# A change to a kernel

A Trainium2 kernel in Tile for eight cores. Each change is traced through the code before it is run; then its result is given, and at the end why.

## The inputs

From the reference program:

~~~python
D_MODEL = 2048
BATCH = 1
SEQ = 512
DEPTH = 1
GRID_W = 64
CTX_LEN = 256
CHUNK = 128
ROWS_PER_CHUNK = CHUNK // GRID_W
MIX_W = D_MODEL
A_WIDTH = MIX_W // 2
A_HEADS = 8
A_HEAD_DIM = A_WIDTH // A_HEADS
B_WIDTH = MIX_W - A_WIDTH
B_HEADS = 4
B_DV = B_WIDTH // B_HEADS
B_DK = B_DV // 2
B_KEY_W = B_HEADS * B_DK
GATE_RANK = 16
GATE_TAU = 16.0
FFN_HIDDEN = -(-8 * D_MODEL // (3 * 256)) * 256
P_IN = 2 * A_WIDTH + 2 * B_KEY_W + 2 * B_WIDTH + 2 * GATE_RANK
EPS = 1e-6
kernel_name = 'hybrid_gmlp_gla_prefix_dit'
_drawn_inputs = setup_float32
def setup_float32(seed: int = 0) -> dict:
    key = jax.random.key(0)
    ks = iter(jax.random.split(key, 32))
    f32 = jnp.float32
    def nrm(shape, scale=1.0):
        return jax.random.normal(next(ks), shape, f32) * scale
    def gain(shape):
        return 1.0 + nrm(shape, 0.05)
    L = DEPTH
    return {
        'x': nrm((BATCH, SEQ, D_MODEL)),
        'c': nrm((BATCH, D_MODEL)),
        'ctx': nrm((BATCH, CTX_LEN, D_MODEL)),
        'c_ctx': nrm((D_MODEL,)),
        'w_mod': nrm((L, D_MODEL, 6 * D_MODEL), 0.5 * D_MODEL ** -0.5),
        'b_mod': nrm((L, 6 * D_MODEL), 0.01),
        'g_pre_mix': gain((L, D_MODEL)),
        'g_post_mix': gain((L, D_MODEL)),
        'g_pre_ffn': gain((L, D_MODEL)),
        'g_post_ffn': gain((L, D_MODEL)),
        'w_in': nrm((L, D_MODEL, P_IN), D_MODEL ** -0.5),
        'gmlp_ln_g': gain((L, A_WIDTH)),
        'gmlp_ln_b': nrm((L, A_WIDTH), 0.01),
        'gmlp_ws': nrm((L, A_HEADS, CHUNK, CHUNK), CHUNK ** -0.5),
        'gmlp_bs': gain((L, A_HEADS, CHUNK)),
        'gla_wd2_fwd': nrm((L, GATE_RANK, B_KEY_W), GATE_RANK ** -0.5),
        'gla_bd_fwd': nrm((L, B_KEY_W), 0.1),
        'gla_wd2_bwd': nrm((L, GATE_RANK, B_KEY_W), GATE_RANK ** -0.5),
        'gla_bd_bwd': nrm((L, B_KEY_W), 0.1),
        'gla_out_g': gain((L, B_WIDTH)),
        'w_out': nrm((L, MIX_W, D_MODEL), MIX_W ** -0.5),
        'w_ffn_in': nrm((L, D_MODEL, 2 * FFN_HIDDEN), D_MODEL ** -0.5),
        'w_ffn_out': nrm((L, FFN_HIDDEN, D_MODEL), FFN_HIDDEN ** -0.5),
    }
def setup_float32(seed=0):
    import zlib
    import numpy as np
    out = dict(_drawn_inputs(seed))
    spreads = {}
    factors = {'ctx': 2.773,
     'c_ctx': 4.233,
     'b_mod': 3.519,
     'g_post_mix': 3.499,
     'g_pre_ffn': 2.853,
     'g_post_ffn': 3.79,
     'gmlp_ln_g': 6.208,
     'gmlp_ln_b': 64.0,
     'gmlp_bs': 6.447,
     'gla_wd2_fwd': 3.473,
     'gla_bd_fwd': 8.0,
     'gla_wd2_bwd': 2.837,
     'gla_bd_bwd': 8.0,
     'gla_out_g': 6.951}
    for name, (base, spread) in spreads.items():
        noise = np.random.default_rng([zlib.crc32(name.encode()), seed]).standard_normal(out[name].shape)
        drawn = base * np.exp(spread * noise) if base else spread * noise
        out[name] = __import__('jax').numpy.asarray(drawn.astype(out[name].dtype))
    for name, factor in factors.items():
        out[name] = (out[name] * factor).astype(out[name].dtype)
    return out
def setup_inputs():
    return {k: jnp.asarray(v).astype(jnp.bfloat16) for k, v in setup_float32(0).items()}
~~~

## The kernel

This version passes the check below.

~~~python
import numpy as np
import concourse.bass as bass
from concourse import mybir
BF = mybir.dt.bfloat16
F32 = mybir.dt.float32
AF = mybir.ActivationFunctionType
OP = mybir.AluOpType
ORDERED = {mybir.EngineType.Activation, mybir.EngineType.SP, mybir.EngineType.Pool, mybir.EngineType.PE}
RG = [list(range(8))]
D = 2048
KT = 16
EPS = 1e-6
CLAMP = 38.0
HID = 704
DBG = {}
def input_shard_spec():
    return {"w_ffn_out": (None, ("core_a", "core_b", "hbm"), None)}
def _decay_tables():
    t = np.arange(128)
    tabs = np.zeros((128, 2, 640), np.float32)
    for d in range(2):
        def span(lo, hi):
            return ((t >= lo) & (t < hi)).astype(np.float32)
        for i in range(128):
            if d == 0:
                a = span(i + 1, 64) if i < 64 else span(64, i + 1)
                s = (i // 64) * 64
                b = span(i + 1, s + 32) if i < s + 32 else span(s + 32, i + 1)
                iq, ik = span(0, i + 1), span(i + 1, 128)
                m = (i // 32) * 32 + 16
                dd = span(m, i + 1) if i >= m else -span(i + 1, m)
            else:
                a = span(64, i) if i >= 64 else span(i, 64)
                s = (i // 64) * 64
                b = span(s + 32, i) if i >= s + 32 else span(i, s + 32)
                iq, ik = span(i, 128), span(0, i)
                m = (i // 32) * 32 + 16
                dd = span(i, m) if i < m else -span(m, i)
            tabs[:, d, i] = a
            tabs[:, d, 128 + i] = b
            tabs[:, d, 256 + i] = iq
            tabs[:, d, 384 + i] = ik
            tabs[:, d, 512 + i] = dd
    return tabs / 16.0
def _consts():
    ident = np.eye(128, dtype=np.float32)
    j = np.arange(128)[:, None]
    i = np.arange(128)[None, :]
    maskf = (j <= i).astype(np.float32)
    maskb = (j >= i).astype(np.float32)
    sel = np.zeros((128, 8, 128), np.float32)
    for R in range(8):
        for a in range(16):
            for g in range(8):
                sel[16 * R + a, g, 8 * a + g] = 1.0
    tot = np.full((128, 1), 1.0 / 16.0, np.float32)
    pad = np.zeros((128, 1), np.float32)
    rep = np.zeros((128, 128), np.float32)
    e5 = np.zeros((128, 128), np.float32)
    for p in range(32):
        rep[p, np.arange(128) % 32 == p] = 1.0
    for m in range(4):
        e5[m, 32 * m:32 * m + 32] = 1.0
    e5[4, 64:96] = 1.0
    return np.concatenate(
        [ident, rep, e5, _decay_tables().reshape(128, -1), tot, pad,
         maskf, maskb, sel.reshape(128, -1)], axis=1)
C_ID, C_REP, C_E5, C_TAB = 0, 128, 256, 384
C_TOT = C_TAB + 1280
C_MF = C_TOT + 2
C_SEL = C_MF + 256
C_W = C_SEL + 1024
class Mem:
    def __init__(self, pool):
        self.pool, self.n = pool, 0
    def at(self, off, shape, dt, name):
        return self.pool.tile(list(shape), dt, name=name, tag=name, offset=off)
def kernel(tc, ins, outs):
    import ml_dtypes
    nc = tc.nc
    out = outs[0]
    bf = ml_dtypes.bfloat16
    ctab = nc.inline_tensor(_consts().astype(bf), name="ctab")
    gm = np.zeros((128, 256), np.float32)
    for p in range(128):
        gm[p, 0:128][np.arange(128) // 8 == p // 8] = 1.0
    for p in range(8):
        gm[p, 128:256][np.arange(128) % 8 == p] = 1.0
    gtab = nc.inline_tensor(gm, name="gtab")
    ps_tab = np.zeros((8, 8, 128), np.float32)
    for r in range(8):
        ps_tab[r, [2 * (r // 2), 2 * (r // 2) + 1], :] = 1.0
    pstab = nc.inline_tensor(ps_tab.astype(bf), name="pstab")
    pid = nc.sync.partition_id()
    dma = nc.sync.dma_start
    with tc.sbuf_pool(name="small", bufs=1) as sm, tc.sbuf_pool(name="big", bufs=1) as bigp, \
            tc.psum_pool(name="psum", bufs=8) as pp, tc.manual_schedule(engines=ORDERED):
        def ps(shape, dt=F32):
            return pp.tile(list(shape), dt, name="ps", tag="ps")
        def t(shape, dt, name, bufs=None):
            if bufs:
                return sm.tile(list(shape), dt, name=name, tag=name, bufs=bufs)
            return sm.tile(list(shape), dt, name=name, tag=name)
        big = Mem(bigp)
        mm = nc.tensor.matmul
        R1 = 0
        R2 = R1 + 22528
        R3 = R2 + 22528
        R4 = R3 + 24576
        R5 = R4 + 32768
        R6 = R5 + 40960
        R7 = R6 + 16384
        wm2 = big.at(R4, [128, 4, KT, 256], BF, "wm2")
        xT = big.at(R3, [128, KT, 768], BF, "xT")
        win = big.at(R2, [128, KT, 544], BF, "win")
        wug = big.at(R7, [128, KT, 256], BF, "wug")
        wm1 = [[big.at(R5 + 8192 * kh + 4096 * m, [128, 8, 256], BF, "wm1%d%d" % (kh, m)) for m in range(2)] for kh in range(2)]
        xg = [big.at(R5 + 16384 + 6144 * q, [128, 8, 4, 96], BF, "xg%d" % q) for q in range(4)]
        xown = big.at(R1, [96, D], BF, "xown")
        junk = big.at(R1 + 4096, [96, 1024], BF, "junk")
        junk2 = big.at(R1 + 6144, [96, 1024], BF, "junk2")
        azs = [big.at(R1 + 8192 + 2048 * i, [128, 2, 256], F32, "az%d" % i) for i in range(3)]
        dT = big.at(R1 + 14336, [128, 768], BF, "dT")
        xsb = [big.at(R1 + 15872 + 768 * q, [128, 4, 96], BF, "xsb%d" % q) for q in range(4)]
        cst = t([128, C_W], BF, "cst")
        gcst = t([128, 256], F32, "gcst")
        gmat, rep8 = gcst[:, 0:128], gcst[0:8, 128:256]
        rows = t([40, 128], BF, "rows")
        rowb = t([8, 128], BF, "rowb")
        ident = cst[:, C_ID:C_ID + 128]
        tabs = cst[:, C_TAB:C_TAB + 1280].rearrange("p (d m) -> p d m", d=2)
        wmod = ins["w_mod"]
        bmod = ins["b_mod"]
        xd, cd = ins["x"], ins["ctx"]
        wi = ins["w_in"]
        W_D, W_K, W_VV, W_V, W_Q = 0, 32, 160, 288, 416
        def ldw(dst0, n, src, parts=1):
            kn = KT // parts
            for p in range(parts):
                dma(out=win[:, kn * p:kn * p + kn, dst0:dst0 + n], in_=wi[0, 128 * kn * p:128 * kn * (p + 1), src].rearrange("(k p) c -> p k c", p=128))
        def ldm(kh, m):
            dma(out=wm1[kh][m][:], in_=wmod[0, 1024 * kh:1024 * kh + 1024, bass.ds(pid * 256 + 2048 * m, 256)].rearrange("(k p) c -> p k c", p=128))
        dma(out=xown[0:64, :], in_=xd[0, bass.ds(pid * 64, 64), :])
        dma(out=xown[64:96, :], in_=cd[0, bass.ds(pid * 32, 32), :])
        dma(out=rows[0:16, :], in_=ins["c"][0, :].rearrange("(k p) -> k p", p=128))
        dma(out=rows[16:32, :], in_=ins["c_ctx"][:].rearrange("(k p) -> k p", p=128))
        dma(out=cst[:, 0:384], in_=ctab[:, 0:384])
        ldm(0, 0)
        ldm(0, 1)
        for m in (0, 1):
            dma(out=rowb[2 * m:2 * m + 2, :], in_=bmod[0, bass.ds(pid * 256 + 2048 * m, 256)].rearrange("(h p) -> h p", p=128))
        dma(out=rowb[4:6, :], in_=ins["g_pre_mix"][0, bass.ds(pid * 256, 256)].rearrange("(h p) -> h p", p=128))
        dma(out=rowb[6:7, :], in_=ins["gla_out_g"][:, bass.ds(pid * 128, 128)])
        dma(out=rowb[7:8, :], in_=ins["gmlp_ln_g"][:, bass.ds(pid * 128, 128)])
        ldm(1, 0)
        ldm(1, 1)
        ldw(W_D, 32, slice(5120, 5152))
        wd2s = t([32, 256], BF, "wd2s")
        nc.vector.memset(wd2s[:], 0.0)
        dma(out=wd2s[0:16, 0:128], in_=ins["gla_wd2_fwd"][0, :, bass.ds((pid // 2) * 128, 128)])
        dma(out=wd2s[16:32, 128:256], in_=ins["gla_wd2_bwd"][0, :, bass.ds((pid // 2) * 128, 128)])
        bd = t([1, 256], BF, "bd")
        dma(out=bd[:, 0:128], in_=ins["gla_bd_fwd"][:, bass.ds((pid // 2) * 128, 128)])
        dma(out=bd[:, 128:256], in_=ins["gla_bd_bwd"][:, bass.ds((pid // 2) * 128, 128)])
        ws = t([128, 128], BF, "ws")
        lbrow = t([1, 128], BF, "lbrow")
        bs = t([1, 128], BF, "bs")
        psel = t([8, 128], BF, "psel")
        b2r = t([5, 256], BF, "b2r")
        nc.vector.memset(b2r[:], 1.0)
        g4r = t([4, 256], BF, "g4r")
        nc.vector.memset(g4r[:], 1.0)
        xres = t([128, 4, 256], BF, "xres")
        wout = t([128, 2, D], BF, "wout")
        modT = t([128, 8, 8], F32, "modT")
        mpar = t([128, 4, 256], F32, "mpar")
        ssall = t([8, 512], BF, "ssall")
        eps_t = t([128, 1], F32, "eps_t")
        nc.vector.memset(eps_t[:], EPS)
        half_t = t([128, 4], F32, "half_t")
        nc.vector.memset(half_t[:], -0.5)
        ones_t = t([128, 128], BF, "ones_t")
        nc.vector.memset(ones_t[:], 1.0)
        ones = ones_t[:]
        def rsqrt(dst, src, n=1):
            nc.gpsimd.tensor_tensor(out=dst, in0=src, in1=half_t[0:src.shape[0], 0:n], op=OP.pow)
        c1 = tc.collective(replica_groups=RG, shared_outs=[modT[:], mpar[:], ssall[:]] + [q[:] for q in xg], sems=7)
        cc = c1.__enter__()
        s_mod, s_mp, s_ss = cc.sems[0:3]
        s_x = cc.sems[3:7]
        lnexp = lambda: nc.scalar.preload_act_table_set("natural_log_exp_and_others")
        lnexp()
        ss = t([96, 2], F32, "ss")
        nc.scalar.activation(junk[:], xown[:, 0:1024], AF.Square, accum_out=ss[:, 0:1])
        nc.vector.tensor_tensor_reduce(out=junk2[:], in0=xown[:, 1024:2048], in1=xown[:, 1024:2048], scale=1.0, scalar=0.0, op0=OP.mult, op1=OP.add, accum_out=ss[:, 1:2])
        ms = t([96, 1], F32, "ms")
        nc.vector.tensor_tensor(out=ms[:], in0=ss[:, 0:1], in1=ss[:, 1:2], op=OP.add)
        rs = t([96, 1], F32, "rs")
        nc.scalar.activation(rs[:], ms[:], AF.Ln, scale=1.0 / D, bias=eps_t[0:96, :])
        nc.scalar.activation(rs[:], rs[:], AF.Exp, scale=-0.5)
        diag = t([96, 96], BF, "diag")
        nc.vector.tensor_scalar(out=diag[:], in0=ident[0:96, 0:96], scalar1=rs[:], scalar2=None, op0=OP.mult)
        qA = [big.at(R6 + 512 * d, [128, 4, 64], BF, "qA%d" % d) for d in range(2)]
        qB = [big.at(R6 + 1024 + 512 * d, [128, 4, 2, 32], BF, "qB%d" % d) for d in range(2)]
        kA = [big.at(R6 + 2048 + 1024 * d, [128, 4, 128], BF, "kA%d" % d) for d in range(2)]
        kB = [big.at(R6 + 4096 + 2048 * d, [128, 4, 2, 128], BF, "kB%d" % d) for d in range(2)]
        kD = [big.at(R6 + 8192 + 4096 * d, [128, 4, 4, 128], BF, "kD%d" % d) for d in range(2)]
        pcr = ps([128, 32], BF)
        nc.tensor.transpose(pcr[:], rows[0:32, :], ident[0:32, 0:32])
        cs = t([128, 2, KT], BF, "cs")
        nc.scalar.activation(cs[:].rearrange("p c k -> p (c k)"), pcr[:], AF.Silu)
        lnexp()
        crep = t([128, KT, 32], BF, "crep")
        xch = []
        for q in range(4):
            px = ps([128, 4, 96])
            for k in range(4):
                mm(px[:, k, :], lhsT=xown[:, 128 * (4 * q + k):128 * (4 * q + k) + 128], rhs=diag[:], start=True, stop=True)
            if q % 2 == 0:
                nc.vector.tensor_copy(xsb[q][:], px[:])
            else:
                nc.scalar.copy(xsb[q][:], px[:])
        def send_x(q):
            inc = cc.remote_dma_broadcast_einops(xg[q][:].rearrange("p r k c -> p r (k c)"), xsb[q][:].rearrange("p k c -> p (k c)"), remote_sem=s_x[q], repeat="R p f -> S p R f")
            cc.wait_inc(s_x[q], inc, acquire=[xg[q][:]])
        send_x(0)
        send_x(1)
        prb = ps([128, 8], BF)
        nc.tensor.transpose(prb[:], rowb[:], ident[0:8, 0:8])
        colb = t([128, 8], F32, "colb")
        nc.vector.tensor_copy(colb[:], prb[:])
        pm = [[ps([128, 2]) for h in range(2)] for m in range(2)]
        for kh in range(2):
            for m in (0, 1):
                for h in range(2):
                    for k in range(8):
                        mm(pm[m][h][:], lhsT=wm1[kh][m][:, k, 128 * h:128 * h + 128], rhs=cs[:, :, 8 * kh + k], start=(kh == 0 and k == 0), stop=(kh == 1 and k == 7))
        msend = t([128, 2, 2, 2], F32, "msend")
        b1 = t([128, 2], F32, "b1")
        nc.vector.tensor_scalar(out=b1[:], in0=colb[:, 2:4], scalar1=1.0, scalar2=None, op0=OP.add)
        for h in range(2):
            nc.vector.tensor_scalar(out=msend[:, h, 1, :], in0=pm[0][h][:], scalar1=colb[:, h:h + 1], scalar2=None, op0=OP.add)
            nc.vector.tensor_scalar(out=msend[:, h, 0, :], in0=pm[1][h][:], scalar1=b1[:, h:h + 1], scalar2=colb[:, 4 + h:5 + h], op0=OP.add, op1=OP.mult)
        inc = cc.remote_dma_broadcast_einops(modT[:], msend[:].rearrange("p h s c -> p (h s c)"), remote_sem=s_mod, repeat="R p f -> S p R f")
        cc.wait_inc(s_mod, inc, acquire=[modT[:]])
        send_x(2)
        send_x(3)
        nc.gpsimd.memset(win[0:1, 0, W_K:W_K + 1], 0.0)
        ldw(W_K, 128, bass.ds((pid // 2) * 128 + 2560, 128), 2)
        ldw(W_Q, 128, bass.ds((pid // 2) * 128 + 2048, 128))
        dma(out=cst[:, 384:C_SEL], in_=ctab[:, 384:C_SEL])
        ldw(W_VV, 128, bass.ds(pid * 128 + 3072, 128))
        ldw(W_V, 128, bass.ds(pid * 128 + 1024, 128))
        dma(out=wug[:, :, 0:128], in_=wi[0, :, bass.ds(pid * 128, 128)].rearrange("(k p) c -> p k c", p=128))
        dma(out=wug[:, :, 128:256], in_=wi[0, :, bass.ds(pid * 128 + 4096, 128)].rearrange("(k p) c -> p k c", p=128))
        dma(out=ws[:], in_=ins["gmlp_ws"][0, bass.ds(pid, 1), :, :].rearrange("o i j -> (o i) j"))
        dma(out=lbrow[:], in_=ins["gmlp_ln_b"][:, bass.ds(pid * 128, 128)])
        dma(out=bs[:], in_=ins["gmlp_bs"][0, bass.ds(pid, 1), :])
        dma(out=psel[:], in_=pstab[bass.ds(pid, 1), :, :].rearrange("o a b -> (o a) b"))
        dma(out=gcst[:], in_=gtab[:, :])
        dma(out=cst[:, C_SEL:C_W], in_=ctab[:, C_SEL:C_W])
        dma(out=b2r[0:4, :], in_=bmod[0, 4096:12288].rearrange("(m c) -> m c", c=2048)[:, bass.ds(pid * 256, 256)])
        for m, nm in ((0, "g_post_mix"), (2, "g_pre_ffn"), (3, "g_post_ffn")):
            dma(out=g4r[m:m + 1, :], in_=ins[nm][:, bass.ds(pid * 256, 256)])
        dma(out=xres[:], in_=xd[0].rearrange("(t r a) (g c) -> r (a g) t c", t=4, r=8, g=8)[bass.ds(pid, 1)].rearrange("o p t c -> (o p) t c"))
        for m in range(4):
            dma(out=wm2[:, m, :, :], in_=wmod[0, :, bass.ds(pid * 256 + 2048 * (m + 2), 256)].rearrange("(k p) c -> p k c", p=128))
        dma(out=wout[:, 0, :], in_=ins["w_out"][0, bass.ds(pid * 128, 128), :])
        dma(out=wout[:, 1, :], in_=ins["w_out"][0, bass.ds(pid * 128 + 1024, 128), :])
        for d in range(2):
            for z in (kA, kB, kD):
                nc.gpsimd.memset(z[d][:], 0.0)
        nc.gpsimd.tensor_copy(crep[:], cs[:, 0, :].unsqueeze(2).to_broadcast([128, KT, 32]))
        wd2 = t([128, 256], BF, "wd2")
        pwd = ps([128, 256])
        mm(pwd[:], lhsT=cst[0:32, C_REP:C_REP + 128], rhs=wd2s[:], start=True, stop=True)
        nc.scalar.copy(wd2[:], pwd[:])
        for k in range(KT):
            R, h = k // 2, k % 2
            src = xg[k // 4][:, :, k % 4, :]
            for (c0, c1_, w, s0, s1) in ((0, 256, 1, 64, 96), (256, 768, 0, 0, 64)):
                dst = xT[:, k, c0:c1_].rearrange("p (r c) -> p r c", r=8)
                sc, sh = modT[:, R, 4 * h + w:4 * h + w + 1], modT[:, R, 4 * h + 2 + w:4 * h + 3 + w]
                if w == 0:
                    nc.vector.tensor_scalar(out=dst, in0=src[:, :, s0:s1], scalar1=sc, scalar2=sh, op0=OP.mult, op1=OP.add)
                else:
                    nc.scalar.activation(dst, src[:, :, s0:s1], AF.Identity, scale=sc, bias=sh)
        pdx, pdc = ps([128, 512]), ps([128, 256])
        for kk in range(4):
            for (pd, c0, c1_) in ((pdx, 256, 768), (pdc, 0, 256)):
                for g4 in range(4):
                    k = 4 * kk + g4
                    mm(pd[32 * g4:32 * g4 + 32, :], lhsT=win[:, k, W_D:W_D + 32], rhs=xT[:, k, c0:c1_], start=(kk == 0), stop=(kk == 3), tile_position=(0, 32 * g4))
        nc.scalar.copy(dT[:, 0:256], pdc[:])
        nc.vector.tensor_copy(dT[:, 256:768], pdx[:])
        GOFF = R5
        E1 = [big.at(GOFF + 4096 * d, [128, 4, 4, 128], BF, "E1%d" % d) for d in range(2)]
        EDq = [big.at(GOFF + 8192 + 1024 * d, [128, 4, 128], BF, "EDq%d" % d) for d in range(2)]
        EDk = [big.at(GOFF + 10240 + 1024 * d, [128, 4, 128], BF, "EDk%d" % d) for d in range(2)]
        qD = [big.at(GOFF + 12288 + 1024 * d, [128, 4, 128], BF, "qD%d" % d) for d in range(2)]
        qI = [big.at(GOFF + 14336 + 1024 * d, [128, 4, 128], BF, "qI%d" % d) for d in range(2)]
        kI = [big.at(GOFF + 16384 + 1536 * d, [128, 6, 128], BF, "kI%d" % d) for d in range(2)]
        kIN = [big.at(GOFF + 19456 + 1536 * d, [128, 6, 128], BF, "kIN%d" % d) for d in range(2)]
        scS = [big.at(GOFF + 22528 + 1024 * d, [128, 4, 128], BF, "scS%d" % d) for d in range(2)]
        Sf = [[big.at(GOFF + 28672 + 2048 * d + 512 * n, [128, 128], F32, "Sf%d%d" % (d, n)) for n in range(4)] for d in range(2)]
        Sb = [big.at(GOFF + 25600 + 1024 * d, [128, 4, 128], BF, "Sb%d" % d) for d in range(2)]
        Sc = [big.at(GOFF + 24576 + 512 * d, [128, 128], F32, "Sc%d" % d) for d in range(2)]
        EC = big.at(GOFF + 27648, [128, 2, 2, 128], BF, "EC")
        Dc = [big.at(GOFF + 28672 + 2048 * d, [128, 4, 128], F32, "Dc%d" % d) for d in range(2)]
        la = big.at(GOFF + 32768, [128, 6, 256], BF, "la")
        kT = big.at(GOFF + 35840, [128, 768], BF, "kT")
        vv = big.at(GOFF + 37376, [128, 6, 128], BF, "vv")
        qT = big.at(GOFF + 38912, [128, 512], BF, "qT")
        def proj(w0, c0, c1_):
            p = ps([128, c1_ - c0])
            for k in range(KT):
                mm(p[:], lhsT=win[:, k, w0:w0 + 128], rhs=xT[:, k, c0:c1_], start=(k == 0), stop=(k == KT - 1))
            return p
        pk = proj(W_K, 0, 256)
        nc.vector.tensor_copy(kT[:, 0:256], pk[:])
        for pr in range(3):
            pl = ps([128, 2, 256])
            mm(pl[:], lhsT=ones[0:1, :], rhs=bd[:].unsqueeze(1).to_broadcast([1, 2, 256]), start=True, stop=False)
            for c in range(2):
                n = 2 * pr + c
                mm(pl[:, c, :], lhsT=dT[:, 128 * n:128 * n + 128], rhs=wd2[:], start=False, stop=(c == 1))
            az = azs[pr]
            nc.scalar.activation(az[:], pl[:], AF.Abs)
            nc.scalar.activation(az[:], az[:], AF.Exp, scale=-1.0)
            nc.scalar.activation(az[:], az[:], AF.Ln, bias=1.0)
            nc.vector.scalar_tensor_tensor(out=la[:, 2 * pr:2 * pr + 2, :], in0=pl[:], scalar=0.0, in1=az[:], op0=OP.min, op1=OP.subtract)
        pk = proj(W_K, 256, 768)
        nc.vector.tensor_copy(kT[:, 256:768], pk[:])
        pk = proj(W_Q, 256, 768)
        nc.vector.tensor_scalar(out=qT[:], in0=pk[:], scalar1=128.0 ** -0.5, scalar2=None, op0=OP.mult)
        tot = t([128, 2, 6], F32, "tot")
        kTv = kT[:].rearrange("p (n i) -> p n i", n=6)
        kx = kTv[:, 2:6, :]
        qx = qT[:].rearrange("p (n i) -> p n i", n=4)
        vg = t([128, 4, 128], F32, "vg")
        def mul(o, a, b):
            nc.vector.tensor_tensor(out=o, in0=a, in1=b, op=OP.mult)
        def e1(d, n):
            pe = ps([128, 512])
            mm(pe[:], lhsT=la[:, 2 + n, 128 * d:128 * d + 128], rhs=tabs[:, d, 0:512], start=True, stop=True)
            nc.scalar.activation(E1[d][:, n, :, :].rearrange("p g i -> p (g i)"), pe[:], AF.Exp)
        def ed(d):
            pdd = ps([128, 4, 128])
            for n in range(4):
                mm(pdd[:, n, :], lhsT=la[:, 2 + n, 128 * d:128 * d + 128], rhs=tabs[:, d, 512:640], start=True, stop=True)
            nc.vector.tensor_scalar(out=Dc[d][:], in0=pdd[:], scalar1=CLAMP, scalar2=-CLAMP, op0=OP.min, op1=OP.max)
            nc.scalar.activation(EDq[d][:], Dc[d][:], AF.Exp)
            nc.scalar.activation(EDk[d][:], Dc[d][:], AF.Exp, scale=-1.0)
        def vtile(n):
            pv = ps([128, 256])
            c0 = 256 + 128 * n
            for k in range(KT):
                mm(pv[:], lhsT=xT[:, k, c0:c0 + 128], rhs=win[:, k, W_VV:W_VV + 256], start=(k == 0), stop=(k == KT - 1))
            nc.vector.tensor_copy(vv[:, 2 + n, :], pv[:, 0:128])
            nc.scalar.activation(vg[:, n, :], pv[:, 128:256], AF.Gelu_apprx_tanh)
        def muls(d):
            ql, kl = (64, 0) if d == 0 else (0, 64)
            mul(kI[d][:, 2:6, :], kx, E1[d][:, :, 3, :])
            mul(qI[d][:], qx, E1[d][:, :, 2, :])
            mul(qA[d][:], qx[:, :, ql:ql + 64], E1[d][:, :, 0, ql:ql + 64])
            mul(kA[d][:, :, kl:kl + 64], kx[:, :, kl:kl + 64], E1[d][:, :, 0, kl:kl + 64])
            for b in range(2):
                q0 = 64 * b + (32 if d == 0 else 0)
                k0 = 64 * b + (0 if d == 0 else 32)
                mul(qB[d][:, :, b, :], qx[:, :, q0:q0 + 32], E1[d][:, :, 1, q0:q0 + 32])
                mul(kB[d][:, :, b, k0:k0 + 32], kx[:, :, k0:k0 + 32], E1[d][:, :, 1, k0:k0 + 32])
            mul(qD[d][:], qx, EDq[d][:])
            for b in range(4):
                mul(kD[d][:, :, b, 32 * b:32 * b + 32], kx[:, :, 32 * b:32 * b + 32], EDk[d][:, :, 32 * b:32 * b + 32])
        pt_ = ps([128, 2, 6])
        for d in range(2):
            for n in range(6):
                mm(pt_[:, d, n:n + 1], lhsT=la[:, n, 128 * d:128 * d + 128], rhs=cst[:, C_TOT:C_TOT + 1], start=True, stop=True)
        nc.scalar.activation(tot[:], pt_[:], AF.Exp)
        pc = ps([128, 2, 2, 128])
        for d in range(2):
            for n in range(2):
                mm(pc[:, d, n, :], lhsT=la[:, n, 128 * d:128 * d + 128], rhs=tabs[:, d, 384:512], start=True, stop=True)
        nc.scalar.activation(EC[:], pc[:], AF.Exp)
        for d in range(2):
            mul(kI[d][:, 0:2, :], kTv[:, 0:2, :], EC[:, d, :, :])
        for n in range(4):
            e1(0, n)
        pv = ps([128, 2, 128])
        for n in range(2):
            for k in range(KT):
                mm(pv[:, n, :], lhsT=xT[:, k, 128 * n:128 * n + 128], rhs=win[:, k, W_VV:W_VV + 128], start=(k == 0), stop=(k == KT - 1))
        nc.vector.tensor_copy(vv[:, 0:2, :], pv[:])
        ed(0)
        for n in range(4):
            e1(1, n)
        muls(0)
        vtile(0)
        ed(1)
        vtile(1)
        muls(1)
        def trans(d):
            ptr = ps([128, 8, 128], BF)
            need = [0, 1] + ([2, 3, 4] if d == 0 else [3, 4, 5])
            for n in need:
                nc.tensor.transpose(ptr[:, n, :], kI[d][:, n, :], ident)
            lo, hi = need[2], need[4] + 1
            nc.scalar.copy(kIN[d][:, 0:2, :], ptr[:, 0:2, :])
            nc.scalar.copy(kIN[d][:, lo:hi, :], ptr[:, lo:hi, :])
        def states(d):
            pkc = ps([128, 2, 128])
            for n in range(2):
                mm(pkc[:, n, :], lhsT=kIN[d][:, n, :], rhs=vv[:, n, :], start=True, stop=True)
            pkx = ps([128, 4, 128])
            corder = [0, 1] if d == 0 else [1, 0]
            xorder = [0, 1, 2, 3] if d == 0 else [3, 2, 1, 0]
            for n in xorder[0:3]:
                mm(pkx[:, n, :], lhsT=kIN[d][:, 2 + n, :], rhs=vv[:, 2 + n, :], start=True, stop=True)
            nc.vector.tensor_copy(Sc[d][:], pkc[:, corder[0], :])
            nc.vector.scalar_tensor_tensor(out=Sf[d][xorder[0]][:], in0=Sc[d][:], scalar=tot[:, d, corder[1]:corder[1] + 1], in1=pkc[:, corder[1], :], op0=OP.mult, op1=OP.add)
            for ii, n in enumerate(xorder):
                nc.gpsimd.tensor_copy(Sb[d][:, n, :], Sf[d][n][:])
                if ii < 3:
                    nc.vector.scalar_tensor_tensor(out=Sf[d][xorder[ii + 1]][:], in0=Sf[d][n][:], scalar=tot[:, d, 2 + n:3 + n], in1=pkx[:, n, :], op0=OP.mult, op1=OP.add)
        def scores(d):
            psc = ps([128, 4, 128])
            for n in range(4):
                for b in range(4):
                    mm(psc[:, n, 32 * b:32 * b + 32], lhsT=kD[d][:, n, b, :], rhs=qD[d][:, n, 32 * b:32 * b + 32], start=(n == 0 and b == 0), stop=False)
                for b in range(2):
                    q0 = 64 * b + (32 if d == 0 else 0)
                    mm(psc[:, n, q0:q0 + 32], lhsT=kB[d][:, n, b, :], rhs=qB[d][:, n, b, :], start=False, stop=False)
                ql = 64 if d == 0 else 0
                mm(psc[:, n, ql:ql + 64], lhsT=kA[d][:, n, :], rhs=qA[d][:, n, :], start=False, stop=(n == 3))
            msk = cst[:, C_MF + 128 * d:C_MF + 128 * d + 128].unsqueeze(1).to_broadcast([128, 4, 128])
            nc.vector.tensor_tensor(out=scS[d][:], in0=psc[:], in1=msk, op=OP.mult)
        uT = t([128, 4, 128], BF, "uT")
        gh = t([128, 4, 128], BF, "gh")
        G = t([128, 4, 128], F32, "G")
        def ug(n):
            pug = ps([128, 2, 128])
            c0 = 256 + 128 * n
            for j in range(2):
                for k in range(KT):
                    mm(pug[:, j, :], lhsT=wug[:, k, 128 * j:128 * j + 128], rhs=xT[:, k, c0:c0 + 128], start=(k == 0), stop=(k == KT - 1))
                if j == 0:
                    nc.scalar.activation(uT[:, n, :], pug[:, 0, :], AF.Gelu_apprx_tanh)
            nc.scalar.activation(gh[:, n, :], pug[:, 1, :], AF.Tanh, scale=0.5)
            nc.vector.scalar_tensor_tensor(out=G[:, n, :], in0=gh[:, n, :], scalar=1.0, in1=pug[:, 1, :], op0=OP.add, op1=OP.mult)
        vtile(2)
        trans(0)
        vtile(3)
        trans(1)
        wf = ins["w_ffn_in"]
        wfih = [big.at(r, [128, 8, 2 * HID], BF, "wfi%d" % i) for i, r in enumerate((R1, R2))]
        def ldwfi(c):
            dst = wfih[c // 4][:, 2 * (c % 4):2 * (c % 4) + 2, :]
            for (o, n, so) in ((0, HID, 0), (HID + 64, 640, 8 * HID), (HID, 64, 8 * HID + 640)):
                dma(out=dst[:, :, o:o + n], in_=wf[0, 256 * c:256 * c + 256, bass.ds(pid * HID + so, n)].rearrange("(k p) c -> p k c", p=128))
        def gated_ldwfi(c):
            nc.gpsimd.memset(wfih[c // 4][0:1, 2 * (c % 4):2 * (c % 4) + 2, 0:1], 0.0)
            ldwfi(c)
        for c in range(3):
            ldwfi(c)
        st = t([128, 4, 6], F32, "st")
        mv = t([128, 4, 2], F32, "mv")
        for n in range(4):
            nc.vector.bn_stats(st[:, n, :], vg[:, n, :])
            nc.vector.bn_aggr(mv[:, n, :], st[:, n, :])
        vr = t([128, 4], F32, "vr")
        nc.vector.tensor_scalar(out=vr[:], in0=mv[:, :, 1], scalar1=EPS, scalar2=None, op0=OP.add)
        vr2 = t([128, 4], F32, "vr2")
        rsqrt(vr2[:], vr[:], 4)
        vn = t([128, 4, 128], BF, "vn")
        for n in range(4):
            nc.vector.tensor_scalar(out=vn[:, n, :], in0=vg[:, n, :], scalar1=mv[:, n, 0:1], scalar2=vr2[:, n:n + 1], op0=OP.subtract, op1=OP.mult)
        pw = ps([128, 128], BF)
        nc.tensor.transpose(pw[:], ws[:], ident)
        wsT = t([128, 128], BF, "wsT")
        wsum = t([1, 128], BF, "wsum")
        nc.vector.tensor_copy(wsT[:], pw[:])
        states(0)
        pws = ps([1, 128])
        mm(pws[:], lhsT=ones[:, 0:1], rhs=wsT[:], start=True, stop=True)
        nc.vector.tensor_copy(wsum[:], pws[:])
        scores(0)
        states(1)
        scores(1)
        pb = ps([128, 128])
        mm(pb[:], lhsT=lbrow[:], rhs=wsum[:], start=True, stop=False)
        mm(pb[:], lhsT=ones[0:1, :], rhs=bs[:], start=False, stop=True)
        bsb = t([128, 128], F32, "bsb")
        nc.scalar.copy(bsb[:], pb[:])
        ug(0)
        lnexp()
        po = ps([128, 4, 128])
        for n in range(4):
            for d in range(2):
                mm(po[:, n, :], lhsT=vv[:, 2 + n, :], rhs=scS[d][:, n, :], start=(d == 0), stop=False)
            for d in range(2):
                mm(po[:, n, :], lhsT=Sb[d][:, n, :], rhs=qI[d][:, n, :], start=False, stop=(d == 1))
        sq = big.at(GOFF, [128, 512], BF, "sq")
        nc.scalar.activation(sq[:], po[:].rearrange("p n i -> p (n i)"), AF.Square)
        pss = ps([128, 512])
        mm(pss[:], lhsT=ones, rhs=sq[:], start=True, stop=True)
        ssm = big.at(GOFF + 6144, [1, 512], BF, "ssm")
        nc.vector.tensor_copy(ssm[:], pss[0:1, :])
        inc = cc.remote_dma_broadcast_einops(ssall[:], ssm[:], remote_sem=s_ss, repeat="R p f -> S (R p) f")
        cc.wait_inc(s_ss, inc, acquire=[ssall[:]])
        gated_ldwfi(3)
        pm2 = ps([128, 256])
        mm(pm2[:], lhsT=cst[0:5, C_E5:C_E5 + 128], rhs=b2r[:], start=True, stop=False)
        for k in range(KT):
            for m in range(4):
                mm(pm2[32 * m:32 * m + 32, :], lhsT=crep[:, k, :], rhs=wm2[:, m, k, :], start=False, stop=(k == KT - 1), tile_position=(0, 32 * m))
        pg4 = ps([128, 256])
        mm(pg4[:], lhsT=cst[0:4, C_E5:C_E5 + 128], rhs=g4r[:], start=True, stop=True)
        gsb = t([128, 256], F32, "gsb")
        nc.scalar.copy(gsb[:], pg4[:])
        mrow = t([128, 256], F32, "mrow")
        nc.vector.tensor_tensor(out=mrow[:], in0=pm2[:], in1=gsb[:], op=OP.mult)
        inc = 0
        for m in range(4):
            inc += cc.remote_dma_broadcast_einops(mpar[:, m, :], mrow[32 * m:32 * m + 16, :], remote_sem=s_mp, repeat="R a f -> S (a R) f")
        cc.wait_inc(s_mp, inc, acquire=[mpar[:]])
        gated_ldwfi(4)
        P1, S2, A2, P3 = [mpar[:, m, :] for m in range(4)]
        a1 = t([128, 2, 128], F32, "a1")
        aT = t([128, 4, 128], BF, "aT")
        bT = t([128, 4, 128], BF, "bT")
        oR = big.at(GOFF + 1024, [128, 4, 128], F32, "oR")
        outgh = t([128, 1], F32, "outgh")
        nc.vector.tensor_scalar(out=outgh[:], in0=colb[:, 6:7], scalar1=0.5, scalar2=None, op0=OP.mult)
        psr = ps([128, 512])
        mm(psr[:], lhsT=psel[:], rhs=ssall[:], start=True, stop=True)
        rb = big.at(GOFF + 3072, [128, 512], F32, "rb")
        nc.scalar.activation(rb[:], psr[:], AF.Ln, scale=1.0 / 256.0, bias=eps_t[:])
        nc.scalar.activation(rb[:], rb[:], AF.Exp, scale=-0.5)
        nc.scalar.preload_act_table(AF.Gelu_apprx_tanh)
        nc.vector.scalar_tensor_tensor(out=oR[:].rearrange("p n i -> p (n i)"), in0=po[:].rearrange("p n i -> p (n i)"), scalar=outgh[:], in1=rb[:], op0=OP.mult, op1=OP.mult)
        def gate(n):
            pa = ps([128, 128])
            mm(pa[:], lhsT=vn[:, n, :], rhs=wsT[:], start=True, stop=True)
            nc.vector.scalar_tensor_tensor(out=a1[:, n % 2, :], in0=pa[:], scalar=colb[:, 7:8], in1=bsb[:], op0=OP.mult, op1=OP.add)
            nc.vector.tensor_tensor(out=aT[:, n, :], in0=a1[:, n % 2, :], in1=uT[:, n, :], op=OP.mult)
            nc.vector.tensor_tensor(out=bT[:, n, :], in0=oR[:, n, :], in1=G[:, n, :], op=OP.mult)
        gate(0)
        ug(1)
        ry = [big.at(R5 + 16384 + 4096 * i, [128, D], BF, "ry%d" % i) for i in range(4)]
        yp = [big.at(R4 + 4096 * i, [128, D], BF, "yp%d" % i) for i in range(4)]
        hall = [big.at(R4 + 16384 + 4096 * i, [128, 8, 256], BF, "hall%d" % i) for i in range(4)]
        x1 = big.at(R6, [128, 4, 256], F32, "x1")
        N0 = R6 + 4096
        zs = [big.at(N0 + 1024 * i, [128, 256], F32, "z%d" % i) for i in range(2)]
        h1s = [big.at(N0 + 2048 + 1024 * i, [128, 256], F32, "h1%d" % i) for i in range(2)]
        hbs = [big.at(N0 + 4096 + 512 * i, [128, 256], BF, "hb%d" % i) for i in range(2)]
        hss = [big.at(N0 + 5120 + 512 * i, [128, 256], BF, "hs%d" % i) for i in range(4)]
        sls = [big.at(N0 + 7168 + 512 * i, [128, 128], F32, "sl%d" % i) for i in range(3)]
        def reduce_rows(src):
            pr = ps([128, 256])
            for g in range(8):
                mm(pr[:], lhsT=cst[:, C_SEL + 128 * g:C_SEL + 128 * g + 128], rhs=src[:, 256 * g:256 * g + 256], start=(g == 0), stop=(g == 7))
            return pr
        def row_ss(src, nm):
            j = t([128, 256], BF, "nj", bufs=2)
            s = t([128, 1], F32, nm + "s", bufs=4)
            nc.scalar.activation(j[:], src, AF.Square, accum_out=s[:])
            return s
        def row_rstd(s, nm, pool):
            pst = ps([128, 1])
            mm(pst[:], lhsT=gmat, rhs=s[:], start=True, stop=True)
            r_ = t([128, 1], F32, nm + "r", bufs=4)
            if pool:
                m_ = t([128, 1], F32, nm + "m", bufs=4)
                nc.vector.tensor_scalar(out=m_[:], in0=pst[:], scalar1=1.0 / D, scalar2=EPS, op0=OP.mult, op1=OP.add)
                rsqrt(r_[:], m_[:])
            else:
                nc.scalar.activation(r_[:], pst[:], AF.Ln, scale=1.0 / D, bias=eps_t[:])
                nc.scalar.activation(r_[:], r_[:], AF.Exp, scale=-0.5)
            return r_
        def run_skewed(gens, starts):
            step, live = 0, set(range(len(gens)))
            while live:
                for i in sorted(live):
                    if step >= starts[i]:
                        try:
                            next(gens[i])
                        except StopIteration:
                            live.discard(i)
                step += 1
        def wout_tile(tt, cc, sem):
            for nb in range(4):
                py = ps([128, 512])
                mm(py[:], lhsT=aT[:, tt, :], rhs=wout[:, 0, 512 * nb:512 * nb + 512], start=True, stop=False)
                mm(py[:], lhsT=bT[:, tt, :], rhs=wout[:, 1, 512 * nb:512 * nb + 512], start=False, stop=True)
                dst = yp[tt][:, 512 * nb:512 * nb + 512]
                if nb == 0:
                    nc.vector.tensor_copy(dst, py[:])
                else:
                    nc.scalar.copy(dst, py[:])
                if nb == 1:
                    yield
            inc = cc.remote_dma_broadcast_einops(ry[tt][:], yp[tt][:], remote_sem=sem, rearrange="R (S a) f -> S (R a) f")
            cc.wait_inc(sem, inc, acquire=[ry[tt][:]])
            if tt < 3:
                gated_ldwfi(5 + tt)
            yield
        def y_chain(tt, cc, sem):
            pr = reduce_rows(ry[tt])
            s1 = row_ss(pr[:], "n1")
            yield
            r1 = row_rstd(s1, "n1", True)
            z = zs[tt % 2]
            nc.vector.scalar_tensor_tensor(out=z[:], in0=pr[:], scalar=r1[:], in1=P1, op0=OP.mult, op1=OP.mult)
            nc.vector.tensor_tensor(out=x1[:, tt, :], in0=z[:], in1=xres[:, tt, :], op=OP.add)
            s2 = row_ss(x1[:, tt, :], "n2")
            yield
            r2 = row_rstd(s2, "n2", True)
            h1 = h1s[tt % 2]
            nc.vector.scalar_tensor_tensor(out=h1[:], in0=x1[:, tt, :], scalar=r2[:], in1=A2, op0=OP.mult, op1=OP.mult)
            hb = hbs[tt % 2]
            nc.vector.tensor_tensor(out=hb[:], in0=h1[:], in1=S2, op=OP.add)
            yield
            ph = ps([128, 2, 128], BF)
            for h in range(2):
                nc.tensor.transpose(ph[:, h, :], hb[:, 128 * h:128 * h + 128], ident)
            hs = hss[tt]
            nc.vector.tensor_copy(hs[:].rearrange("p (h g a) -> p h g a", h=2, g=8), ph[:].rearrange("p h (a g) -> p h g a", g=8))
            inc = cc.remote_dma_broadcast_einops(hall[tt][:], hs[:], remote_sem=sem, repeat="R p f -> S p R f")
            cc.wait_inc(sem, inc, acquire=[hall[tt][:]])
            yield
        wfo = big.at(R5, [128, 6, D], BF, "wfo")
        hid = big.at(R5 + 24576 + 8192, [128, 6, 512], BF, "hid")
        def ffn_in_tile(tt):
            def hmul(pq, off):
                for k in range(KT):
                    g, h = k // 2, k % 2
                    mm(pq, lhsT=wfih[k // 8][:, k % 8, off:off + 128], rhs=hall[tt][:, :, 128 * h + 16 * g:128 * h + 16 * g + 16], start=(k == 0), stop=(k == KT - 1))
            cols = slice(128 * tt, 128 * tt + 128)
            for i in range(5):
                pab = ps([128, 2, 128])
                hmul(pab[:, 0, :], 128 * i)
                yield
                hmul(pab[:, 1, :], HID + 64 + 128 * i)
                sl = sls[i % 3]
                nc.scalar.activation(sl[:], pab[:, 0, :], AF.Silu)
                nc.vector.tensor_tensor(out=hid[:, i, cols], in0=sl[:], in1=pab[:, 1, :], op=OP.mult)
                yield
            pab = ps([128, 128])
            hmul(pab[:], 640)
            sl = sls[2]
            nc.scalar.activation(sl[64:128, :], pab[0:64, :], AF.Silu)
            nc.vector.tensor_tensor(out=hid[64:128, 5, cols], in0=sl[64:128, :], in1=pab[64:128, :], op=OP.mult)
            yield
        def steps(g, n=100):
            for _ in range(n):
                if next(g, "end") == "end":
                    return
        c1.__exit__(None, None, None)
        with tc.collective(replica_groups=RG, shared_outs=[r[:] for r in ry] + [h[:] for h in hall], sems=8) as cc:
            s_y, s_h = cc.sems[0:4], cc.sems[4:8]
            W = [wout_tile(tt, cc, s_y[tt]) for tt in range(4)]
            C = [y_chain(tt, cc, s_h[tt]) for tt in range(4)]
            F = [ffn_in_tile(tt) for tt in range(4)]
            steps(W[0])
            gate(1)
            steps(W[1])
            ug(2)
            next(C[0])
            gate(2)
            next(W[2])
            next(C[0])
            steps(W[2])
            next(C[1])
            ug(3)
            nc.scalar.preload_act_table(AF.Silu)
            next(C[0])
            next(C[1])
            next(C[2])
            next(C[0])
            gate(3)
            next(W[3])
            next(C[1])
            next(C[2])
            steps(W[3])
            steps(F[0], 1)
            next(C[1])
            next(C[2])
            steps(F[0], 2)
            next(C[3])
            next(C[2])
            steps(F[0], 1)
            next(C[3])
            steps(F[0], 2)
            next(C[3])
            steps(F[0], 2)
            next(C[3])
            nc.gpsimd.memset(wfo[0:1, :, 0:1], 0.0)
            nc.gpsimd.memset(wfo[0:64, 5, :], 0.0)
            nc.gpsimd.memset(hid[0:64, 5, :], 0.0)
            for k in range(5):
                dma(out=wfo[:, k, :], in_=ins["w_ffn_out"][0, 128 * k:128 * k + 128, :])
            dma(out=wfo[64:128, 5, :], in_=ins["w_ffn_out"][0, 640:704, :])
            for tt in range(4):
                steps(F[tt])
        lnexp()
        rf = [big.at(R4 + 4096 * i, [128, D], BF, "rf%d" % i) for i in range(4)]
        fp = [big.at(R3 + 4096 * i, [128, D], BF, "fp%d" % i) for i in range(4)]
        ofin = [big.at(R1 + 4096 * i, [128, 8, 256], BF, "ofin%d" % i) for i in range(4)]
        z3s = [big.at(N0 + 1024 * i, [128, 256], F32, "z3%d" % i) for i in range(2)]
        obs = [big.at(N0 + 2048 + 512 * i, [128, 256], BF, "ob%d" % i) for i in range(4)]
        def ffn_out_tile(tt, cc, sems):
            for nb in range(4):
                py = ps([128, 512])
                for k in range(6):
                    mm(py[:], lhsT=hid[:, k, 128 * tt:128 * tt + 128], rhs=wfo[:, k, 512 * nb:512 * nb + 512], start=(k == 0), stop=(k == 5))
                dst = fp[tt][:, 512 * nb:512 * nb + 512]
                if nb % 2 == 0:
                    nc.vector.tensor_copy(dst, py[:])
                else:
                    nc.scalar.copy(dst, py[:])
                if len(sems) == 4:
                    inc = cc.remote_dma_broadcast_einops(rf[tt][:, 512 * nb:512 * nb + 512], dst, remote_sem=sems[nb], rearrange="R (S a) f -> S (R a) f")
                    cc.wait_inc(sems[nb], inc, acquire=[rf[tt][:, 512 * nb:512 * nb + 512]])
                elif nb == 3:
                    inc = cc.remote_dma_broadcast_einops(rf[tt][:], fp[tt][:], remote_sem=sems[0], rearrange="R (S a) f -> S (R a) f")
                    cc.wait_inc(sems[0], inc, acquire=[rf[tt][:]])
                yield
        def f_chain(tt, cc, sem):
            pr = reduce_rows(rf[tt])
            s3 = row_ss(pr[:], "n3")
            yield
            r3 = row_rstd(s3, "n3", False)
            yield
            z = z3s[tt % 2]
            nc.vector.scalar_tensor_tensor(out=z[:], in0=pr[:], scalar=r3[:], in1=P3, op0=OP.mult, op1=OP.mult)
            ob = obs[tt]
            nc.vector.tensor_tensor(out=ob[:], in0=z[:], in1=x1[:, tt, :], op=OP.add)
            inc = cc.remote_dma_broadcast_einops(ofin[tt][:], ob[:], remote_sem=sem, repeat="R p f -> S p R f")
            cc.wait_inc(sem, inc, acquire=[ofin[tt][:]])
            yield
            dma(out=out[0, 128 * tt:128 * tt + 128, :].rearrange("(r a) (g c) -> (a g) r c", a=16, g=8), in_=ofin[tt][:])
            yield
        with tc.collective(replica_groups=RG, shared_outs=[r[:] for r in rf] + [o[:] for o in ofin], sems=11) as cc:
            s_f, s_o = cc.sems[0:7], cc.sems[7:11]
            run_skewed([ffn_out_tile(tt, cc, s_f[tt:tt + 1] if tt < 3 else s_f[3:7]) for tt in range(4)] + [f_chain(tt, cc, s_o[tt]) for tt in range(4)],
                       [0, 4, 8, 12, 6, 10, 14, 16])
~~~

## The check

Each version is built for the chip and then run in the instruction-level simulator with its race detector on. The run must end, and the outputs must be finite and agree with the reference within bounds. A version can fail by a data race, a semaphore race, a deadlock, NaN or inf, wrong values, a read of memory that it has not written, or a refusal by the build. The simulator fills memory that was never written with NaN and refuses most reads of bytes that still belong to an earlier tile. Tile gives a tile its slot at its first write; tiles of one tag take their slots in the order in which the code first writes them, while other ready work may be reordered; a deadlock over slots is found when the kernel is built. The race detector takes semaphore waits and drains, with what follows from them, as order. Queue order serves between TensorE's matmuls and transposes, except in the row-tile case below; on another engine it does not order a compute instruction's write after an earlier compute instruction's read, whatever the distance. It also counts as data races, when nothing orders them, two engines on one PSUM bank and 32-partition quadrant, reads included; two matmuls from different row tiles of one tiling mode into one bank and quadrant; and two Pool instructions in which different Q7 cores both read or both write the same 16 partitions, the cores being counted from each operand's start partition. A wait on an engine's compute instruction covers its earlier compute instructions. Most reads of SBUF or PSUM bytes last written under another tensor's name are refused, padding included.

## Change 1, to the kernel above

~~~diff
--- before.py
+++ after.py
@@ -399,6 +399,10 @@
         ed(1)
         vtile(1)
         muls(1)
+        pg4 = ps([128, 256])
+        mm(pg4[:], lhsT=cst[0:4, C_E5:C_E5 + 128], rhs=g4r[:], start=True, stop=True)
+        gsb = t([128, 256], F32, "gsb")
+        nc.scalar.copy(gsb[:], pg4[:])
         def trans(d):
             ptr = ps([128, 8, 128], BF)
             need = [0, 1] + ([2, 3, 4] if d == 0 else [3, 4, 5])
@@ -438,15 +442,23 @@
         gh = t([128, 4, 128], BF, "gh")
         G = t([128, 4, 128], F32, "G")
         def ug(n):
-            pug = ps([128, 2, 128])
             c0 = 256 + 128 * n
-            for j in range(2):
+            def proj_t(j):
+                p = ps([128, 128])
                 for k in range(KT):
-                    mm(pug[:, j, :], lhsT=wug[:, k, 128 * j:128 * j + 128], rhs=xT[:, k, c0:c0 + 128], start=(k == 0), stop=(k == KT - 1))
-                if j == 0:
-                    nc.scalar.activation(uT[:, n, :], pug[:, 0, :], AF.Gelu_apprx_tanh)
-            nc.scalar.activation(gh[:, n, :], pug[:, 1, :], AF.Tanh, scale=0.5)
-            nc.vector.scalar_tensor_tensor(out=G[:, n, :], in0=gh[:, n, :], scalar=1.0, in1=pug[:, 1, :], op0=OP.add, op1=OP.mult)
+                    mm(p[:], lhsT=wug[:, k, 128 * j:128 * j + 128], rhs=xT[:, k, c0:c0 + 128], start=(k == 0), stop=(k == KT - 1))
+                return p
+            p = proj_t(0)
+            nc.scalar.activation(uT[:, n, :], p[:], AF.Gelu_apprx_tanh)
+            yield
+            p = proj_t(1)
+            nc.scalar.activation(gh[:, n, :], p[:], AF.Tanh, scale=0.5)
+            nc.vector.scalar_tensor_tensor(out=G[:, n, :], in0=gh[:, n, :], scalar=1.0, in1=p[:], op0=OP.add, op1=OP.mult)
+            yield
+        def steps(g, n=100):
+            for _ in range(n):
+                if next(g, "end") == "end":
+                    return
         vtile(2)
         trans(0)
         vtile(3)
@@ -462,6 +474,18 @@
             ldwfi(c)
         for c in range(3):
             ldwfi(c)
+        pw = ps([128, 128], BF)
+        nc.tensor.transpose(pw[:], ws[:], ident)
+        wsT = t([128, 128], BF, "wsT")
+        wsum = t([1, 128], BF, "wsum")
+        nc.vector.tensor_copy(wsT[:], pw[:])
+        states(0)
+        pws = ps([1, 128])
+        mm(pws[:], lhsT=ones[:, 0:1], rhs=wsT[:], start=True, stop=True)
+        nc.vector.tensor_copy(wsum[:], pws[:])
+        scores(0)
+        states(1)
+        scores(1)
         st = t([128, 4, 6], F32, "st")
         mv = t([128, 4, 2], F32, "mv")
         for n in range(4):
@@ -474,25 +498,18 @@
         vn = t([128, 4, 128], BF, "vn")
         for n in range(4):
             nc.vector.tensor_scalar(out=vn[:, n, :], in0=vg[:, n, :], scalar1=mv[:, n, 0:1], scalar2=vr2[:, n:n + 1], op0=OP.subtract, op1=OP.mult)
-        pw = ps([128, 128], BF)
-        nc.tensor.transpose(pw[:], ws[:], ident)
-        wsT = t([128, 128], BF, "wsT")
-        wsum = t([1, 128], BF, "wsum")
-        nc.vector.tensor_copy(wsT[:], pw[:])
-        states(0)
-        pws = ps([1, 128])
-        mm(pws[:], lhsT=ones[:, 0:1], rhs=wsT[:], start=True, stop=True)
-        nc.vector.tensor_copy(wsum[:], pws[:])
-        scores(0)
-        states(1)
-        scores(1)
         pb = ps([128, 128])
         mm(pb[:], lhsT=lbrow[:], rhs=wsum[:], start=True, stop=False)
         mm(pb[:], lhsT=ones[0:1, :], rhs=bs[:], start=False, stop=True)
         bsb = t([128, 128], F32, "bsb")
         nc.scalar.copy(bsb[:], pb[:])
-        ug(0)
+        steps(ug(0))
         lnexp()
+        pa = ps([128, 4, 128])
+        for n in range(4):
+            mm(pa[:, n, :], lhsT=vn[:, n, :], rhs=wsT[:], start=True, stop=True)
+        a1 = t([128, 4, 128], F32, "a1")
+        nc.vector.scalar_tensor_tensor(out=a1[:], in0=pa[:], scalar=colb[:, 7:8], in1=bsb[:].unsqueeze(1).to_broadcast([128, 4, 128]), op0=OP.mult, op1=OP.add)
         po = ps([128, 4, 128])
         for n in range(4):
             for d in range(2):
@@ -513,10 +530,6 @@
         for k in range(KT):
             for m in range(4):
                 mm(pm2[32 * m:32 * m + 32, :], lhsT=crep[:, k, :], rhs=wm2[:, m, k, :], start=False, stop=(k == KT - 1), tile_position=(0, 32 * m))
-        pg4 = ps([128, 256])
-        mm(pg4[:], lhsT=cst[0:4, C_E5:C_E5 + 128], rhs=g4r[:], start=True, stop=True)
-        gsb = t([128, 256], F32, "gsb")
-        nc.scalar.copy(gsb[:], pg4[:])
         mrow = t([128, 256], F32, "mrow")
         nc.vector.tensor_tensor(out=mrow[:], in0=pm2[:], in1=gsb[:], op=OP.mult)
         inc = 0
@@ -525,7 +538,6 @@
         cc.wait_inc(s_mp, inc, acquire=[mpar[:]])
         gated_ldwfi(4)
         P1, S2, A2, P3 = [mpar[:, m, :] for m in range(4)]
-        a1 = t([128, 2, 128], F32, "a1")
         aT = t([128, 4, 128], BF, "aT")
         bT = t([128, 4, 128], BF, "bT")
         oR = big.at(GOFF + 1024, [128, 4, 128], F32, "oR")
@@ -539,13 +551,11 @@
         nc.scalar.preload_act_table(AF.Gelu_apprx_tanh)
         nc.vector.scalar_tensor_tensor(out=oR[:].rearrange("p n i -> p (n i)"), in0=po[:].rearrange("p n i -> p (n i)"), scalar=outgh[:], in1=rb[:], op0=OP.mult, op1=OP.mult)
         def gate(n):
-            pa = ps([128, 128])
-            mm(pa[:], lhsT=vn[:, n, :], rhs=wsT[:], start=True, stop=True)
-            nc.vector.scalar_tensor_tensor(out=a1[:, n % 2, :], in0=pa[:], scalar=colb[:, 7:8], in1=bsb[:], op0=OP.mult, op1=OP.add)
-            nc.vector.tensor_tensor(out=aT[:, n, :], in0=a1[:, n % 2, :], in1=uT[:, n, :], op=OP.mult)
+            nc.vector.tensor_tensor(out=aT[:, n, :], in0=a1[:, n, :], in1=uT[:, n, :], op=OP.mult)
             nc.vector.tensor_tensor(out=bT[:, n, :], in0=oR[:, n, :], in1=G[:, n, :], op=OP.mult)
         gate(0)
-        ug(1)
+        steps(ug(1))
+        gate(1)
         ry = [big.at(R5 + 16384 + 4096 * i, [128, D], BF, "ry%d" % i) for i in range(4)]
         yp = [big.at(R4 + 4096 * i, [128, D], BF, "yp%d" % i) for i in range(4)]
         hall = [big.at(R4 + 16384 + 4096 * i, [128, 8, 256], BF, "hall%d" % i) for i in range(4)]
@@ -652,38 +662,33 @@
             nc.scalar.activation(sl[64:128, :], pab[0:64, :], AF.Silu)
             nc.vector.tensor_tensor(out=hid[64:128, 5, cols], in0=sl[64:128, :], in1=pab[64:128, :], op=OP.mult)
             yield
-        def steps(g, n=100):
-            for _ in range(n):
-                if next(g, "end") == "end":
-                    return
         c1.__exit__(None, None, None)
         with tc.collective(replica_groups=RG, shared_outs=[r[:] for r in ry] + [h[:] for h in hall], sems=8) as cc:
             s_y, s_h = cc.sems[0:4], cc.sems[4:8]
             W = [wout_tile(tt, cc, s_y[tt]) for tt in range(4)]
             C = [y_chain(tt, cc, s_h[tt]) for tt in range(4)]
             F = [ffn_in_tile(tt) for tt in range(4)]
+            u2, u3 = ug(2), ug(3)
             steps(W[0])
-            gate(1)
+            steps(u2)
+            gate(2)
             steps(W[1])
-            ug(2)
             next(C[0])
-            gate(2)
+            next(u3)
+            next(C[0])
+            steps(u3)
+            nc.scalar.preload_act_table(AF.Silu)
+            gate(3)
             next(W[2])
+            next(C[1])
             next(C[0])
             steps(W[2])
             next(C[1])
-            ug(3)
-            nc.scalar.preload_act_table(AF.Silu)
+            next(W[3])
             next(C[0])
+            steps(W[3])
             next(C[1])
             next(C[2])
-            next(C[0])
-            gate(3)
-            next(W[3])
-            next(C[1])
-            next(C[2])
-            steps(W[3])
-            steps(F[0], 1)
             next(C[1])
             next(C[2])
             steps(F[0], 2)
@@ -691,6 +696,7 @@
             next(C[2])
             steps(F[0], 1)
             next(C[3])
+            next(C[2])
             steps(F[0], 2)
             next(C[3])
             steps(F[0], 2)
~~~

### Trace

1. Hunks in order.
 - `pg4`, `gsb`: one PSUM slot of tag "ps", one ACT copy, moved to after `muls(1)`.
 - `ug` becomes a generator with two one-bank tiles in place of `pug`; `steps` is defined earlier.
 - `pw`, `wsT`, `wsum`, `states`, `scores` move in front of the `bn_stats` block.
 - `steps(ug(0))`; new `pa` [128,4,128] (one bank) and `a1` [128,4,128] F32, in place of `a1` [128,2,128] and a `pa` per gate.
 - `gate` loses its matmul; `steps(ug(1))` and `gate(1)` run before `c1.__exit__`.
 - The order of W, C, u2, u3 and F changes.

2. `pg4` early. `mm(pg4[:], lhsT=cst[0:4, C_E5:C_E5 + 128], rhs=g4r[:], ...)` reads `g4r` rows 0, 2, 3 from DMAs issued before the `xres` load, and row 1 from `memset(g4r[:], 1.0)`. `cst[:, 0:384]` is loaded near the start and C_E5 = 256 lies inside it. `gsb` is read only by `mrow`, later. Is anything between dependent on a slot that `pg4` holds? The ACT copy follows at once and frees it. Closed by `nc.scalar.copy(gsb[:], pg4[:])`.

3. Generator. `steps(ug(0))` calls `next` until "end": proj_t(0), Gelu, yield, proj_t(1), Tanh, `G`, yield, end. A bare generator call would emit nothing, but every use is driven: ug(0), ug(1) and u2 by `steps`, u3 by `next(u3)` then `steps(u3)`. gate(2) and gate(3) come after `steps(u2)` and `steps(u3)`. Each tile holds one 16-matmul group, start at k=0 and stop at k=15, so no two groups share a bank. ACT and DVE both read the second tile, but `in0=gh` makes the DVE read wait for the Tanh.

4. Moved states and scores. `states` reads `kIN` from `trans`, `vv` from `vtile` and from the copy of `pv`, and `tot`, all written earlier. `pws` reads `wsT`, which is written just above. On Pool, `rsqrt(vr2[:], vr[:], 4)` now follows eight `Sb` copies. Could that close a cycle? Those copies need `Sf`, which needs `pkc` and `pkx`; their matmuls precede `pa` on PE. `pa` needs `vn`, hence the rsqrt, hence the copies, all behind earlier PE work. There is no cycle.

5. New `pa`. Four matmuls with start=True go to columns 0-127, 128-255, 256-383 and 384-511 of one bank. Does a later start destroy an earlier result? The Trainium skill's PSUM page says `first_mm` clears bits and not data, and each region takes one matmul only. So the values stay. The DVE instruction has one PSUM input (`pa`), an SBUF `bsb` with step 0 over n, and a [128,1] F32 scalar `colb[:, 7:8]`; the shapes all match [128,4,128]. `colb` column 7 is `gmlp_ln_g`, as before. `aT` then multiplies `a1[:, n, :]` by `uT[:, n, :]`: same values as before.

6. PSUM slots. Around the longest hold, `po` lives from its matmuls to `oR`; between come `pss`, `pm2`, `psr`, so about four of eight slots are live. In the chains, `pr` lives through two steps. For C[0] the tile of u3 and `pst` may be alive with it; for C[1], the `py` tiles of W[2]. Each is drained by ACT or DVE behind matmuls already issued. Eight slots suffice.

7. Chain counts. C[0]: steps 1 and 2 around `next(u3)`, 3 after C[1]'s first, 4 after `next(W[3])`. C[1]: 1, 2 after `steps(W[2])`, then 3 and 4 after `steps(W[3])`. C[2]: 1 and 2 interleaved there, 3 after C[3]'s first, 4 at the added `next(C[2])`. C[3]: four. No next meets StopIteration. W[2] and W[3] each take one `next`, then `steps`. Each `reduce_rows(ry[tt])` comes after the full W[tt], so the wait for `s_y[tt]` has been written. F[0] takes 2+1+2+2 = 7 of its 11 steps, starting after C[0]'s fourth, where `hall[0]` is filled. aT and bT for tile 2 are made before W[2], those for tile 3 before W[3].

8. Tables and regions. u2 and u3 use Gelu and Tanh ahead of the Silu preload. `ug` reads `xT` (R3) and `wug` (R7); `fp` takes R3 only in the last collective. Nothing written in the reordered part covers R3 or R7: N0 + 8704 = 156160, below R7 = 159744.

9. Space. `a1` grows from 1024 to 2048 bytes per partition. Is there room? The big pool ends at R7 + 8192: R7 = 22528+22528+24576+32768+40960+16384 = 159744, end 167936. Small pool, each tile padded to 32 bytes:
 - cst 5920, gcst 1024, rows and rowb 512, wd2s and bd 1024, ws/lbrow/bs/psel 1024, b2r and g4r 1024: 10528.
 - xres 2048, wout 8192, modT 256, mpar 4096, ssall 1024: 26144.
 - eps and half 64, ones 256, ss/ms/rs 96, diag 192, cs 64, crep 1024, colb/msend/b1 96, wd2 512, tot 64: 28512.
 - vg 2048, uT 1024, gh 1024, G 2048, st 96, mv/vr/vr2 96, vn 1024, wsT and wsum 512, bsb 512: 36896.
 - gsb and mrow 2048, a1 2048, aT and bT 2048, outgh 32: 43072.
 - nj 2 x 512, three sums x 4 x 32 = 384, five r/m tags x 4 x 32 = 640: 45120.

10. Total 167936 + 45120 = 213056. The Trainium skill's SBUF page gives 224 KiB active less 16 KiB of descriptor scratch, about 208 KiB = 212992. The new total is 64 bytes over. The kernel before had 212032, that is 960 bytes free, which agrees with its passing. The growth of 1024 exceeds that room. No other tag shrinks: `gsb` merely moves, and the `pug` change is PSUM. Without padding of the many 4-byte tiles (n1s, n1r and so on) the sum would fit by around a kilobyte, so the finding rests on the 32-byte padding and on the limit being 208 KiB exactly.

11. Weighing. Ordering, PSUM use, chain counts and values all close. The one fault found is space: `a1 = t([128, 4, 128], F32, "a1")` pushes the small pool past what the big pool leaves, by 64 bytes, and this is met at build before anything runs. The margin is thin, so a pass remains possible if the limit is a little wider. The forecast is a refusal by the build for lack of SBUF.

Verdict before the run: the build refuses it (chance of passing: 36 in 100).

### Result

The version was refused by the build.

~~~text
ValueError: Not enough space for pool "big" with 164 kb per partition, max_allocated=0 in MemoryType.SB. There was 163.78125 kb per partition left
Pool allocated at kernel.py:96
~~~

## Trying a fix

Steps 9 and 10 found it, though they count 64 bytes over. The 164 kb of `big` are 167936 bytes and the 163.78125 kb left are 167712, so 224 are missing. `a1` can take the slot of `vg`, equally large and last read for `vn`.

~~~diff
--- before.py
+++ after.py
@@ -509,5 +509,5 @@
         for n in range(4):
             mm(pa[:, n, :], lhsT=vn[:, n, :], rhs=wsT[:], start=True, stop=True)
-        a1 = t([128, 4, 128], F32, "a1")
+        a1 = t([128, 4, 128], F32, "vg")
         nc.vector.scalar_tensor_tensor(out=a1[:], in0=pa[:], scalar=colb[:, 7:8], in1=bsb[:].unsqueeze(1).to_broadcast([128, 4, 128]), op0=OP.mult, op1=OP.add)
         po = ps([128, 4, 128])
~~~

The small pool loses the 2048 bytes of tag `a1`, against 224 needed. With one buffer, `a1` waits for the last read of `vg`, the DVE instructions that make `vn`; these precede it in DVE order, and `pa` needs `vn` anyway, so no cycle arises. The single DVE instruction fills `a1` before any gate reads it. The remaining risk is a fault in the reordered chains that the refusal hid, but their counts and PSUM slots close. Chance of passing: 88 in 100.

The patched version passed the check.

The run confirms that sharing the slot of `vg` frees enough space and that nothing else in the change fails the check; the patched version was not run on a chip. The patch cures the fault. All of the change stays, F32 included, and no overlap is given up, because `a1` needs `pa`, which needs every `vn` slice it multiplies. The run does not show how many bytes are spare.

## Why change 1 failed

The rule is that both SBUF pools have to fit together in one partition, whatever the order of the instructions. `small` is opened first and `big` gets what it leaves; the tile sizes come from the code. What protected these lines before the change was the two-slice `a1` of 1024 bytes: with it `big` would have had 168736 bytes, a spare of 800.

On a chip. The build refuses this version, so no program exists and nothing reaches a chip.

The trace in hindsight. Steps 9 to 11 decided it, by the right cause. Step 10 is false in "The new total is 64 bytes over": the message gives 224. Its "that is 960 bytes free" for the kernel before should be 800. Step 11 repeats "by 64 bytes". The tile sum of 45120 recounts correctly from the printed tiles. Against a limit of 212992, 45280 bytes are in use or reserved, so 160 lie outside the listed tiles, and what they are is not shown. The result settles the doubt in step 11: the limit was no wider. The patched version keeps the reordering, so its run bears out the conclusions of steps 2 to 8 that nothing there fails the check.

To carry over. When a change enlarges or adds an SBUF tile, add up all the SBUF pools that are open together in bytes per partition with padding and compare the growth with the spare room, allowing for some bytes beyond the listed tiles.
